# A change to a kernel

A Trainium2 kernel in raw Bass. Each change is traced through the code before it is run; then its result is given, and at the end why.

## The inputs

From the reference program:

~~~python
D_MODEL = 2048
BATCH = 1
SEQ = 256
DEPTH = 2
HEAD_DIM = 64
A_Q_HEADS = D_MODEL // (2 * HEAD_DIM)
A_KV_HEADS = 2
A_WINDOW = 128
B_HEADS = D_MODEL // (2 * HEAD_DIM)
C_HEADS = D_MODEL // HEAD_DIM
C_PAIRS = ((128, 1), (512, 4), (2048, 16))
BLOCK = 128
D_FF = ((8 * D_MODEL // 3 + 255) // 256) * 256
N_EVEN = (DEPTH + 1) // 2
N_ODD = DEPTH // 2
EVEN_IN = (A_Q_HEADS + 2 * A_KV_HEADS + 3 * B_HEADS) * HEAD_DIM
EVEN_OUT = (A_Q_HEADS + B_HEADS) * HEAD_DIM
ODD_IN = 3 * C_HEADS * HEAD_DIM
ODD_OUT = C_HEADS * HEAD_DIM
RMS_EPS = 1e-6
kernel_name = 'hybrid_swa_sink_stickbreak_dilated'
_drawn_inputs = setup_inputs
def setup_inputs(seed: int = 0) -> dict:
    key = jax.random.key(seed)
    ks = jax.random.split(key, 15)
    def normal(k, shape, scale):
        return jax.random.normal(k, shape, jnp.float32) * scale
    out_scale = (2.0 * DEPTH) ** -0.5
    return {
        'x': normal(ks[0], (BATCH, SEQ, D_MODEL), 1.0),
        'attn_norm': 1.0 + normal(ks[1], (DEPTH, D_MODEL), 0.1),
        'ffn_norm': 1.0 + normal(ks[2], (DEPTH, D_MODEL), 0.1),
        'even_w_in': normal(ks[3], (N_EVEN, D_MODEL, EVEN_IN), D_MODEL ** -0.5),
        'even_q_norm': 1.0 + normal(ks[4], (N_EVEN, HEAD_DIM), 0.1),
        'even_k_norm': 1.0 + normal(ks[5], (N_EVEN, HEAD_DIM), 0.1),
        'even_sinks': normal(ks[6], (N_EVEN, A_Q_HEADS), 0.5),
        'even_w_out': normal(ks[7], (N_EVEN, EVEN_OUT, D_MODEL), EVEN_OUT ** -0.5 * out_scale),
        'odd_w_in': normal(ks[8], (N_ODD, D_MODEL, ODD_IN), D_MODEL ** -0.5),
        'odd_q_norm': 1.0 + normal(ks[9], (N_ODD, HEAD_DIM), 0.1),
        'odd_k_norm': 1.0 + normal(ks[10], (N_ODD, HEAD_DIM), 0.1),
        'odd_w_out': normal(ks[11], (N_ODD, ODD_OUT, D_MODEL), ODD_OUT ** -0.5 * out_scale),
        'ffn_w_gate': normal(ks[12], (DEPTH, D_MODEL, D_FF), D_MODEL ** -0.5),
        'ffn_w_up': normal(ks[13], (DEPTH, D_MODEL, D_FF), D_MODEL ** -0.5),
        'ffn_w_down': normal(ks[14], (DEPTH, D_FF, D_MODEL), D_FF ** -0.5 * out_scale),
    }
def setup_inputs(seed=0):
    import zlib
    import numpy as np
    out = dict(_drawn_inputs(seed))
    spreads = {}
    factors = {'even_q_norm': 6.21,
     'even_k_norm': 5.646,
     'even_sinks': 23.683,
     'odd_q_norm': 4.162,
     'odd_k_norm': 4.096}
    for name, (base, spread) in spreads.items():
        noise = np.random.default_rng([zlib.crc32(name.encode()), seed]).standard_normal(out[name].shape)
        drawn = base * np.exp(spread * noise) if base else spread * noise
        out[name] = __import__('jax').numpy.asarray(drawn.astype(out[name].dtype))
    for name, factor in factors.items():
        out[name] = (out[name] * factor).astype(out[name].dtype)
    return out
~~~

## The kernel

This version passes the check below. Parts that the changes do not touch are left out, as marked.

~~~python
from contextlib import ExitStack, contextmanager
import numpy as np
import concourse.bass as bass
from concourse import mybir
F32 = mybir.dt.float32
F32R = mybir.dt.float32r
U16 = mybir.dt.uint16
ALU = mybir.AluOpType
ACT = mybir.ActivationFunctionType
AX_X = mybir.AxisListType.X
P = 128
HD = 64
GROUP = 8
NB = 512
CHUNK = 4 * NB
HALF = CHUNK // 2
RAW = 4
SPLIT = 4
AHEAD = 3
# ... lines 20 to 38 stand in the diff
        out.append(at + 2)
        at += len(PARTS[of])
    return out, at
# ... lines 42 to 46 left out
class Count:
    def __init__(self):
        self.c, self.per, self.i = 0, 0, None
    def past(self, n):
        return self.i is not None or self.c >= n
    def value(self, more=0, unit=1):
        at = (self.c + more) * unit
        return at if self.i is None else self.i * (self.per * unit) + at
    def slot(self, ring, more=0):
        assert self.per % ring == 0
        return (self.c + more) % ring
    def turn(self, ring, more=0, plus=0, unit=1):
        at = ((self.c + more) // ring + plus) * unit
# ... lines 60 to 62 left out
        self.half = Count()
        self.chunk = Count()
        self.made = Count()
        self.raw = Count()
        self.up = Count()
        self.sums = Count()
        self.mix = Count()
        self.direct = Count()
        self.ffn = Count()
        self.silu = Count()
        self.form = Count()
# ... lines 74 to 82 left out
        self.pair = Count()
        self.hT = Count()
        self.kt = Count()
        self.sets = [Count(), Count()]
    @contextmanager
    def loop(self, eng, rounds, sets=(0, 0), **per):
        known = {"half": self.half, "chunk": self.chunk, "made": self.made, "raw": self.raw, "up": self.up,
                 "sums": self.sums, "mix": self.mix, "silu": self.silu, "direct": self.direct, "norm": self.norm, "qkT": self.qkT, "pair": self.pair,
                 "hT": self.hT, "kt": self.kt}
        every = [(v, per.get(k, 0)) for k, v in known.items()] + list(zip(self.sets, sets))
        start = [v.c for v, _ in every]
        with eng.Fori(0, rounds) as i:
            for v, k in every:
                v.i, v.per = (i, k) if k else (None, 0)
            yield i
            for (v, k), c in zip(every, start):
                assert v.c in (c, c + k), (v.c, c, k)
                v.i, v.c, v.per = None, c + rounds * k, 0
def steps_at(slots, k):
    at, pairs, lag = slots
# ... lines 103 to 126 left out
    for j, (at, merge) in enumerate(CHAINS_A):
# ... lines 128 to 130 left out
    at = 4 * g
# ... lines 132 to 142 left out
def make_constants(n_a, n_c):
# ... lines 144 to 151 left out
    parts = {
        "b_keep": keep,
        "b_mask": np.where(keep, 0.0, NEG),
        "ident": np.eye(P),
        "tri": np.where(q >= k, -1.0, 0.0),
        "ones": np.full((P, P), -1.0),
# ... lines 158 to 160 left out
    bias = np.stack([np.float32(2.0 ** (-8.0 * (h + 1) / n)) * -np.maximum(dist, 0.0) + mask for h, n, mask in masked])
    bias = bias.reshape(len(masked) // 2, 2, P, S384).transpose(0, 2, 1, 3)
    return np.concatenate([v.astype(np.float32) for v in parts.values()], 1), \
        {n: v.shape[1] for n, v in parts.items()}, bias.astype(np.float32)
def decoder_kernel(nc, widths, x_in, attn_norm, ffn_norm, even_w_in, even_q_norm, even_k_norm, even_sinks,
                   even_w_out, odd_w_in, odd_q_norm, odd_k_norm, odd_w_out, w_gate, w_up, w_down,
                   consts, bias_in, out):
    _, SEQ, D = x_in.shape
    FF = w_gate.shape[2]
    MT = SEQ // P
    KT = D // P
    JB = D // NB
    XQ = 3
    FB = FF // NB
    FK = FF // P
# ... lines 176 to 180 left out
    OFF, at = {}, 0
    for name, width in widths.items():
        OFF[name] = at
        at += width
    BIG = ("b_keep", "b_mask", "tri", "ones")
    CONSTS = len(widths) - 1 - len(BIG) + 8 + 1
# ... lines 187 to 193 stand in the diff
            return stack.enter_context(nc.sbuf_tensor(name, shape, dt))
        def sem(name):
            return ctx.enter_context(nc.semaphore(name))
        sb("to_2k", [P, 480], F32)
        raw = sb("raw", [P, RAW, CHUNK], F32)
        w_hi = sb("w_hi", [P, SPLIT, HALF], F32R)
        w_lo = sb("w_lo", [P, SPLIT, HALF], F32R)
# ... lines 201 to 207 stand in the diff
            silu_g = sb("silu_g", [P, MT, NB], F32, s1)
            hid = sb("hid", [P, MT, NB], F32, s1)
            words = sb("words", [P, 2, MT, NB], U16, s1)
# ... lines 211 to 219 stand in the diff
        k_nat = sb("k_nat", [P, MT, NB], F32)
        v_nat = sb("v_nat", [P, MT, NB], F32)
        qT = sb("qT", [P, 4, SEQ], F32)
        kT = sb("kT", [P, 4, SEQ], F32)
# ... lines 224 to 227 left out
        p_buf = sb("p_buf", [P, 2, S384], F32)
        t_buf = sb("t_buf", [P, 2, S384], F32)
        with ExitStack() as s3:
            p_words = sb("p_words", [P, 2, 2, 2, S384], U16, s3)
# ... lines 232 to 242 stand in the diff
        c = {n: sb(n, [P, w], F32) for n, w in widths.items()}
        ident = c["ident"]
# ... lines 245 to 266 left out
        down_formed, down_fhi, down_flo = sem("down_formed"), sem("down_fhi"), sem("down_flo")
        x_summed, form_made, fhi_ready, flo_ready = sem("x_summed"), sem("form_made"), sem("fhi_ready"), sem("flo_ready")
        direct_free, one_out, mix_made, mix_two, mixed, gated = sem("direct_free"), sem("one_out"), sem("mix_made"), sem("mix_two"), sem("mixed"), sem("gated")
# ... lines 270 to 280 left out
        acc_free = [sem(f"acc_free{i}") for i in range(2)]
        gainT_done = sem("gainT_done")
        gains_ready = sem("gains_ready")
        x_ready = sem("x_ready")
# ... lines 285 to 310 left out
        words_ready = sem("words_ready")
# ... lines 312 to 318 left out
        wordsT_loaded = sem("wordsT_loaded")
        hT_ready = sem("hT_ready")
# ... lines 321 to 333 left out
        result_ready = sem("result_ready")
# ... lines 335 to 379 left out
        def walk(eng, e):
# ... lines 381 to 441 left out
            def block(acc_set, src=(xT_hi, xT_lo), extra=None, first=False, added=None, then="plain"):
                x0 = n.xT.c // JB * JB if n.xT.c % JB else n.xT.c - JB
                for k in range(8):
# ... lines 445 to 447 left out
                    if extra:
                        extra(k)
            def residual(banks):
                e.residual(banks)
                n.x.c += 1
# ... lines 453 to 466 stand in the diff
                if step == JB:
                    e.rms()
# ... lines 469 to 521 left out
            def feed_forward(layer):
# ... lines 523 to 544 left out
                def stage_high(q):
                    e.stage_high(q)
                def stage_low(q):
                    e.stage_low(q)
                    n.kt.c += 1
                def make_sums(step, since, more):
                    e.sums(step, since, more)
                    if step == 2:
                        n.sums.c += 1
                def eights(ks, ahead, extra, stop=False, held=False):
                    kinds = 2 * len(ks) * ("pair",) + ahead
                    for i in range(2 * len(ks)):
                        kt = 2 * ks[0] + i
                        half(hi=kinds[i + AHEAD], lo=kinds[i + AHEAD - 1], kt=kt, start=kt == 0, held=held and kt == 0,
# ... lines 559 to 565 stand in the diff
                            e.direct_out(1, 1)
# ... lines 567 to 603 stand in the diff
                    kinds = [kind for v in of for kind in PARTS[v]] + AHEAD * ["pair" if p == 0 else "plain"]
                    for q, what in enumerate(of):
                        for i in range(len(PARTS[what])):
# ... lines 607 to 629 left out
                            for v in sevens:
# ... lines 631 to 633 left out
                                if to in (-5, -4, -3):
                                    since = begin[v] - 2 - max([begin[u] + len(PARTS["seven"]) for u in sevens if u < v], default=0)
# ... lines 636 to 638 left out
                                if to == -2:
                                    e.form_low()
                                    n.form.c += 1
                            if stages:
                                stage_low(following % DOWN_PAIRS)
# ... lines 644 to 654 stand in the diff
                    if layer == 0:
                        turn_early(h - FIRST_TURN)
                    if 0 <= after < 4:
                        for i in ((0,), (1,), (2, 3), (4, 5))[after]:
                            e.mix_last(i)
                        if after == 3:
# ... lines 661 to 672 stand in the diff
                    down_residual(3)
            e.begin()
# ... lines 675 to 788 left out
        def _(sp):
# ... lines 790 to 800 left out
            def pair_chunk(layer, k, cols, halves, freed, of=(w_gate, w_up)):
                sp.wait_ge(lo_ready, n.half.value(-freed))
                s, u = n.chunk.slot(RAW), n.up.slot(RAW)
                dst = raw[:, s, :].rearrange("p (t w n) -> p w t n", t=2, w=2)
                rows = slice(2 * k * P, (2 * k + 2) * P)
                for w, loaded in ((1, raw_loaded[s]), (0, up_loaded[u])):
                    sp.dma_start(dst[:, w, :, :],
                                 of[1 - w][layer][rows, cols[1 - w]].rearrange("(t p) n -> p t n", p=P)).then_inc(loaded, 16)
                n.chunk.c += 1
                n.up.c += 1
                n.half.c += halves
# ... lines 812 to 838 left out
            def turn_weights():
                turned.c += 1
                b = (turned.c - 1) % 2
                sp.wait_ge(p_split, turned.c)
                if turned.c > 2:
                    sp.wait_ge(pt_merged, 2 * (turned.c - 2))
                sp.dma_start_transpose(p_wordsT[:, b, :, :, :].rearrange("p w h (k q) -> p (w h k) q", q=P),
                                       p_words[:, b, :, :, :].rearrange("p w h k -> p (w h k)")
                                       ).then_inc(p_turned[b], 16)
# ... lines 848 to 854 stand in the diff
                n.hT.c += 1
            def load_bias(s):
                if s >= 2:
                    sp.wait_ge(max_made, s - 1)
                sp.dma_start(bias[:, s % 2, :, :], bias_in[s]).then_inc(bias_loaded[s % 2], 16)
            def after(turns, chunks):
                return {k: turns[c] for k, c in chunks if c in turns}
            def out_projection(w, turns={}):
                for which in (range(3), [3]):
                    for j in range(JB):
                        first = 3 * j if len(which) == 3 else 12 + j
                        columns(w, slice(j * NB, (j + 1) * NB), which,
                                after(turns, [(k, first + i) for i, k in enumerate(which)]))
            def feed_forward(layer):
                columns(w_gate[layer], slice(0, NB), after={1: lambda: turn_x(0), 2: lambda: turn_x(1), 3: lambda: turn_x(2)})
# ... lines 870 to 891 stand in the diff
            first = even_w_in[0].rearrange("(c t p) n -> c p t n", t=2, p=P)
            def half_load(h, loaded):
                sp.dma_start(raw[:, h // 2, (h % 2) * HALF:(h % 2 + 1) * HALF].rearrange("p (t n) -> p t n", t=2),
                             first[h][:, :, 0:NB]).then_inc(loaded, 16)
# ... lines 896 to 950 left out
                pool.tensor_tensor(rstd[:, :], msq[:, :], c["half"][:, 0:MT], ALU.pow).then_inc(rstd_ready, 1)
# ... lines 952 to 954 left out
                pool.tensor_tensor(hrstd[:, 0:w], hsum[:, 0:w], c["half"][:, 0:w], ALU.pow).then_inc(hrstd_ready, 1)
# ... lines 956 to 974 left out
        def _(act):
# ... lines 976 to 1100 left out
            def attend(what, j, gone, kind, kt0, slope, kv, scored=None):
# ... lines 1102 to 1129 left out
                if what == "score":
# ... lines 1131 to 1133 left out
                    for b in range(2):
                        for m, (lo, hi) in enumerate(((0, P), (P, S384))):
                            last = act.activation(p_buf[:, b, lo:hi], s_buf[:, b, lo:hi], ACT.Exp,
                                                  bias=nmax[:, b, m:m + 1], accum_out=den[:, b, m:m + 1])
# ... lines 1138 to 1150 left out
            def gate(acc_set, banks):
# ... lines 1152 to 1154 left out
                if n.sets[1].past(1):
                    act.wait_ge(acc_free[1], n.sets[1].value())
                for m in range(MT):
                    last = act.activation(silu_g[:, m, :], banks[m][:, :], ACT.Silu, scale=rstd[:, m:m + 1])
                last.then_inc(acc_free[acc_set], 1)
# ... lines 1160 to 1170 stand in the diff
                    act.activation(hid[:, 0, :], work[2][:, :], ACT.Copy)
                if i == 1:
                    act.wait_ge(half_used, n.half.value(1))
# ... lines 1174 to 1183 stand in the diff
                    m = i // 2 - 1
                    act.wait_ge(mixed, n.mix.value(unit=MT) + m + 1)
                    act.activation(silu_g[:, m, :], silu_g[:, m, :], ACT.Silu, scale=rstd[:, m:m + 1]).then_inc(gated, 1)
            def mix_last(i):
                n = e.n
                if i == 0:
                    act.wait_ge(mix_two, n.mix.value())
                    act.wait_ge(half_used, n.half.value(-1))
                    act.activation(shared[:, 0, :], one_g, ACT.Copy).then_inc(one_out, 1)
# ... lines 1193 to 1208 stand in the diff
        @block.vector
        def _(dve):
            def split(kind="plain"):
# ... lines 1212 to 1215 left out
                dve.wait_ge(hi_ready, n.made.value(1))
# ... lines 1217 to 1219 left out
            def make_sums(step, since, more):
                n = e.n
                assert (n.raw.c + more) % 2 == 0
                chunk = raw[:, n.raw.slot(2 * RAW, more) // 2, :].rearrange("p (b n) -> p b n", n=NB)
                if step == 0:
                    dve.wait_ge(lo_ready, n.made.value(-since))
                    dve.wait_ge(flo_ready, n.ffn.value())
                    dve.wait_ge(raw_loaded[n.raw.slot(2 * RAW, more) // 2], n.raw.turn(2 * RAW, more, plus=1, unit=16))
                    dve.wait_ge(up_loaded[n.up.slot(2 * RAW, more) // 2], n.up.turn(2 * RAW, more, plus=1, unit=16))
                    dve.tensor_tensor(sums[:, 2:4, :], chunk[:, 1:3, :],
                                      chunk[:, 0:1, :].broadcast_to([P, 2, NB]), ALU.add).then_inc(sums_made, 1)
                else:
                    dve.wait_ge(sums_made, n.sums.value(unit=3) + step)
                    out, a, b = ((1, sums[:, 2, :], chunk[:, 2, :]), (0, sums[:, 1, :], chunk[:, 3, :]))[step - 1]
                    dve.tensor_tensor(sums[:, out, :], a, b, ALU.add).then_inc(sums_made, 1)
            def x_forms(k):
                n = e.n
                done = n.ffn.value()
# ... lines 1238 to 1260 stand in the diff
                    dve.wait_ge(half_used, n.half.value(-i - 1))
                    dve.wait_ge(direct_free, n.direct.value(unit=4))
                    dve.wait_ge(one_out, n.mix.value(1))
                    dve.tensor_tensor(shared[:, 0, :], shared[:, 0, :], six, ALU.subtract).then_inc(mix_made, 1)
                    dve.tensor_tensor(silu_g[:, 0, :], one_g, silu_g[:, 0, :], ALU.add).then_inc(mixed, 1)
                if i == 2:
                    dve.wait_ge(mix_made, made + 1)
                    dve.tensor_tensor(shared[:, 1, :], shared[:, 0, :], five, ALU.add).then_inc(mix_made, 1)
                if i == 3:
                    dve.wait_ge(mix_made, made + 2)
                    dve.tensor_tensor(silu_g[:, 1, :], shared[:, 1, :], silu_g[:, 1, :], ALU.add).then_inc(mixed, 1)
                if i == 5:
# ... lines 1273 to 1280 stand in the diff
                    dve.wait_ge(mix_two, n.mix.value(1))
                    dve.wait_ge(sumsq_ready, n.rms.value(unit=JB))
                    xs = x[:, :, j * NB:(j + 1) * NB]
                    last = dve.tensor_tensor(xs, (silu_g, hid)[i - 7][:, :, :], xs, ALU.add)
                    last.then_inc(result_ready if final else x_ready, MT if final else 1)
                elif i == 7:
                    dve.wait_ge(mix_two, n.mix.value(1))
                    dve.wait_ge(gated, n.silu.value(unit=MT) + MT)
                    for m in range(MT):
                        last = dve.scalar_tensor_tensor(out=hid[:, m, :], in0=hid[:, m, :], scalar=rstd[:, m:m + 1],
                                                        in1=silu_g[:, m, :], op0=ALU.mult, op1=ALU.mult)
                    last.then_inc(acc_free[1], 1)
            def mix_last(i):
                n = e.n
                made = n.mix.value(unit=2)
                first, second = (x[:, :, j * NB:(j + 1) * NB] for j in (2, 3))
# ... lines 1297 to 1383 left out
            def xT_low(gain, j, needs, pair):
                for t in range(0 if e.n.xT.c else 2, 4):
                    kt = 4 * j + t
                    if t % 2 == 0:
                        dve.wait_ge(xhi_ready, e.n.xT.value(unit=2) + t // 2 + 1)
                    last = dve.scalar_tensor_tensor(
                        out=xT_lo[:, kt, :], in0=xT_banks(j, pair)[t // 2][:, (t % 2) * SEQ:(t % 2 + 1) * SEQ],
                        scalar=gains[:, gain * KT + kt:gain * KT + kt + 1], in1=xT_hi[:, kt, :].bitcast(F32),
                        op0=ALU.mult, op1=ALU.subtract)
                last.then_inc(xT_ready, 1)
# ... lines 1394 to 1491 left out
            def partial(banks, j):
# ... lines 1493 to 1495 left out
                for m in range(MT):
                    xs = x[:, m, j * NB:(j + 1) * NB]
                    last = dve.tensor_tensor(xs, banks[m][:, :], xs, ALU.add)
                last.then_inc(acc_free[j % 2], 1)
            def residual(banks):
# ... lines 1501 to 1505 left out
                for m in range(MT):
                    xs = x[:, m, j * NB:(j + 1) * NB]
                    last = dve.tensor_tensor(xs, banks[m][:, :], xs, ALU.add)
                last.then_inc(x_ready, 1)
            def down_residual(j, behind):
# ... lines 1511 to 1514 left out
                for m in range(MT):
# ... lines 1516 to 1519 left out
                    xs = x[:, m, j * NB:(j + 1) * NB]
                    last = dve.tensor_tensor(xs, work[2 * (j - 2) + m], xs, ALU.add)
                    if final:
                        last.then_inc(result_ready, 1)
                if not final:
                    last.then_inc(x_ready, 1)
            def up(acc_set, banks):
                n = e.n
# ... lines 1528 to 1556 stand in the diff
                dve.tensor_tensor(stage_lo[:, s:s + 2, :], hT[:, 2 * q:2 * q + 2, :],
                                  stage_hi[:, s:s + 2, :].bitcast(F32), ALU.subtract).then_inc(slo_ready, 1)
            def make_forms(step, q):
                n = e.n
# ... lines 1561 to 1568 stand in the diff
                    dve.wait_ge(down_formed, made + 1)
                    dve.tensor_tensor(down_forms[:, 3, :], down_forms[:, 2, :], b1, ALU.add).then_inc(down_formed, 1)
                if step == 2:
                    dve.wait_ge(down_formed, made + 2)
                    dve.tensor_tensor(down_forms[:, 0, :], b0, down_forms[:, 3, :], ALU.subtract).then_inc(down_formed, 1)
# ... lines 1574 to 1587 stand in the diff
        def _(pe):
            scored_soft = Count()
# ... lines 1590 to 1602 left out
            def seven_part(part, f, layer, first, last, closes, staged, begins):
                n = e.n
                s = n.half.slot(SPLIT)
# ... lines 1606 to 1612 stand in the diff
                wh, wl = ([w[:, s, i * NB:(i + 1) * NB] for i in range(2)] for w in (w_hi, w_lo))
                pe.wait_ge(lo_ready, n.half.value(1))
                if part == 0:
                    if staged is None:
                        pe.wait_ge(flo_ready, layer + 1)
                    else:
                        pe.wait_ge(down_flo, n.form.value())
                        pe.wait_ge(slo_ready, n.taken.value(1))
# ... lines 1621 to 1630 stand in the diff
                    three(work[1], *xs[1][1], wh[0], wl[0], False, closes)
                    done = three(six, *fs[3], wh[1], wl[1], first, last)
                if part == 3:
# ... lines 1634 to 1797 left out
def kernel(**inputs):
# ... lines 1799 to 1803 left out
    consts, widths, bias = make_constants(inputs['even_sinks'].shape[1], inputs['x'].shape[2] // HD)
    arrays, args = {}, []
    for name, a in [(name, inputs[name]) for name in _INS] + [('consts', consts), ('bias', bias)]:
        a = _np.ascontiguousarray(a)
        arrays[f"in_{name}_dram"] = a
        args.append(nc.dram_tensor(f"in_{name}_dram", a.shape, _mybir.dt.from_np(a.dtype), kind="ExternalInput").ap())
    args.append(nc.dram_tensor("out_0_dram", inputs['x'].shape, _mybir.dt.float32, kind="ExternalOutput").ap())
# ... lines 1811 to 1813 left out
~~~

## The check

Each version is built for the chip and then run in the instruction-level simulator with its race detector on. The run must end, and the outputs must be finite and agree with the reference within bounds. A version can fail by a data race, a semaphore race, a deadlock, NaN or inf, wrong values, a read of memory that it has not written, or a refusal by the build. The simulator fills memory that was never written with NaN and refuses most reads of bytes that still belong to an earlier tile.

## Change 1, to the kernel above

~~~diff
--- before.py
+++ after.py
@@ -20,19 +20,20 @@
 EPS = 1e-6
 NEG = -1e30
 S384 = 3 * P
-BODY = ("seven", "eight", "eight", "seven", "eight", "eight", "eight", "eight")
+BODY = ("seven", "eight", "seven", "eight", "eight", "eight", "seven", "eight")
 PARTS = {"seven": ("two", "one", "sums_a", "sums_b"), "eight": ("pair", "pair"), "last": ("first", "second")}
 KINDS = tuple(kind for of in BODY for kind in PARTS[of])
-FIRST_K = 4
-SEVENS = tuple((FIRST_K + i) % len(BODY) for i, of in enumerate(BODY) if of == "seven")
+FIRST_K = 5
+SEVENS = tuple(sorted((FIRST_K + i) % len(BODY) for i, of in enumerate(BODY) if of == "seven"))
+STAGE_K = 8
 DOWN_PAIRS = 22
-DOWN_SEVENS = ((6, 9, 12, 15, 18, 21), (10, 13, 16, 18))
+DOWN_SEVENS = ((7, 11, 14, 18, 21), (9, 12, 15, 18))
 DOWN = tuple(tuple("seven" if q in at else "last" if (p, q) == (1, DOWN_PAIRS - 1) else "eight"
                    for q in range(DOWN_PAIRS)) for p, at in enumerate(DOWN_SEVENS))
-HIDDEN_MERGE, HIDDEN_WORDS, HIDDEN_LAST = 4, 7, 11
+HIDDEN_MERGE, HIDDEN_WORDS, HIDDEN_LAST = 4, 8, 12
 STAGED = 4
 SECOND_MIX = (0, 1, 2, 4, 5, 6, 7, 9, 11)
-FIRST_TURN = 13
+FIRST_TURN = 12
 def ends_of_use(body):
     at, out = 0, []
     for of in body:
@@ -187,7 +188,7 @@
     EXTRA = len(KINDS) - 2 * len(BODY)
     HALVES = 4 + 8 * 8 + 2 * 4 * 8 + 3 * CG * 8 + 2 * (2 * FB * 8 + (FB - 1) * EXTRA
                                                     + sum(len(PARTS[of]) for half in DOWN for of in half))
-    assert DOWN_PAIRS == FK // 2 and DOWN[0][-1] == "seven" and BODY.index("seven") == 0
+    assert DOWN_PAIRS == FK // 2 and DOWN[0][-1] == "seven" and BODY[0] == "seven" and FB % 2
     BQ = AQ + 2 * AK
     with ExitStack() as ctx:
         def sb(name, shape, dt, stack=ctx):
@@ -201,7 +202,7 @@
         xT_hi = sb("xT_hi", [P, KT, SEQ], F32R)
         xT_lo = sb("xT_lo", [P, KT, SEQ], F32R)
         x = sb("x", [P, MT, D], F32)
-        stage_hi, stage_lo = (t[:, 2 * FIRST_K:2 * FIRST_K + 2 * STAGED, :] for t in (xT_hi, xT_lo))
+        stage_hi, stage_lo = (t[:, STAGE_K:STAGE_K + 2 * STAGED, :] for t in (xT_hi, xT_lo))
         with ExitStack() as s1:
             sums = sb("sums", [P, 4, NB], F32, s1)
             hT = sb("hT", [P, FK, SEQ], F32, s1)
@@ -211,9 +212,10 @@
             wordsT = sb("wordsT", [P, 2, MT, 4, P], U16, s1)
             form_hi = sb("form_hi", [P, len(SEVENS), 4, P], F32R, s1)
             form_lo = sb("form_lo", [P, len(SEVENS), 4, P], F32R, s1)
-        shared = words[:, :, :, :].rearrange("p w m n -> p (w m n)").bitcast(F32).rearrange("p (m n) -> p m n", n=NB)
-        xs_sum = sums[:, 0:2, :].rearrange("p f (t s) -> p f t s", t=2)
-        forms = sums[:, 2:4, :].rearrange("p f (c q) -> p f c q", q=P)
+            shared = sb("shared", [P, MT, NB], F32, s1)
+        xs_sum = [of.rearrange("p (t s) -> p t s", t=2) for of in (sums[:, 0, :], sums[:, 1, :], shared[:, 0, :])]
+        forms = [of.rearrange("p (c q) -> p c q", q=P) for of in (sums[:, 2, :], sums[:, 3, :], shared[:, 1, :])]
+        down_forms = silu_g[:, 0, :].rearrange("p (c q) -> p c q", q=P)
         oT_hi = sb("oT_hi", [P, KT, SEQ], F32R)
         oT_lo = sb("oT_lo", [P, KT, SEQ], F32R)
         q_nat = sb("q_nat", [P, MT, NB], F32)
@@ -232,11 +234,10 @@
         t_hi = sb("t_hi", [P, 2, S384], F32R)
         t_lo = sb("t_lo", [P, 2, S384], F32R)
         p_wordsT = sb("p_wordsT", [P, 2, 2, 2, S384], U16)
-        bias = sb("bias", [P, 2, 2, S384], F32)
         t_two = sb("t_two", [P, 2, S384], F32)
         tri_r = sb("tri_r", [P, P], F32R)
         n_wordsT = sb("n_wordsT", [P, 2, MT, 4, P], U16)
-        down_forms = n_wordsT[:, 0, :, :, :].rearrange("p m t q -> p (m t q)").bitcast(F32).rearrange("p (c q) -> p c q", q=P)
+        bias = sb("bias", [P, 2, 2, S384], F32)
         q_wordsT = q_nat[:, :, :].rearrange("p m n -> p (m n)").bitcast(U16).rearrange(
             "p (w m t q) -> p w m t q", w=2, m=MT, t=4)
         x_wordsT = (n_wordsT[:, :, :, :, :], q_wordsT)
@@ -453,14 +454,17 @@
             def down_residual(j, behind=0):
                 e.down_residual(j, behind)
                 n.x.c += 1
-            def mix(i, out=None, turning=0):
-                e.mix(i, out, turning)
+            def mix(i, out=None):
+                e.mix(i, out)
+                if i == 5:
+                    n.sets[1].c += 1
                 if out and i >= 7:
                     n.x.c += 1
+                if i == 7 and not out:
+                    n.sets[1].c += 1
+                    n.silu.c += 1
                 if i == (8 if out else 7):
                     n.mix.c += 1
-                    n.silu.c += 0 if out else 1
-                    n.sets[1].c += 1 if out else 2
             def rms(step):
                 if 0 <= step < JB:
                     e.squares(step, n.x.c - JB + step + 1)
@@ -559,7 +563,7 @@
                              first_sets=kt == 2 and not held, stop=stop and kt == KT - 1, direct_stop=not stop and kt == 2 * SEVENS[-1] - 1)
                         extra(i)
                 def seven(f):
-                    kinds = PARTS["seven"] + AHEAD * ("pair",)
+                    kinds = PARTS["seven"] + (("pair", "pair") + PARTS["seven"] if f < len(SEVENS) - 1 else AHEAD * ("pair",))
                     for i in range(len(PARTS["seven"])):
                         last = f == len(SEVENS) - 1
                         if last and i == 2:
@@ -567,37 +571,49 @@
                         half(hi=kinds[i + AHEAD], lo=kinds[i + AHEAD - 1], part=i, f=f, layer=layer, first=f == 0, last=last, closes=last)
                         if last and i in (1, 2):
                             e.direct_out(2 * i - 2, 1)
-                def sums_ahead(i):
-                    if i in (4, 5, 6):
-                        make_sums(i - 4, 7, 1 if i == 4 else 0)
-                def units(j, more):
-                    def middle(i):
-                        if i < 3:
-                            make_sums(i, 3, 1 if i == 0 else 0)
-                        if i == 2:
-                            e.hidden_words()
-                        if i >= 2 and not more:
-                            stage_high(i - 2)
-                            stage_low(i - 2)
+                def sums_far(i, since):
+                    if i in (2, 3, 4):
+                        make_sums(i - 2, since, 1 if i == 2 else 0)
+                def sums_near(i):
+                    if i == 0:
+                        for step in range(3):
+                            make_sums(step, 3, 0)
+                def take_words(w):
+                    e.hidden_words(w)
+                def take_hidden(j, w):
+                    e.hidden(j, w)
+                    if w:
+                        n.hT.c += 1
+                def first_pairs(extra, held):
+                    eights(range(SEVENS[0]), PARTS["seven"][:AHEAD], extra, held=held)
                     seven(0)
-                    eights((5, 6), PARTS["seven"][:AHEAD], middle)
+                def units(more):
+                    def between(i):
+                        sums_near(i)
+                        take_words(i)
+                        if not more:
+                            stage_high(i)
+                            stage_low(i)
                     seven(1)
+                    eights((6,), PARTS["seven"][:AHEAD], between)
+                    seven(2)
                     n.direct.c += 1
-                def take_hidden(j):
-                    e.hidden(j)
-                    n.hT.c += 1
-                def tail(j, i):
-                    if i == 0:
-                        take_hidden(j)
-                    mix(i)
-                def body_tail(j):
-                    def with_tail(i):
-                        if i < 4:
-                            tail(j, i)
-                        else:
-                            sums_ahead(i)
-                            tail(j, i)
-                    eights(range(FIRST_K), PARTS["seven"][:AHEAD], with_tail, held=True)
+                def body(j):
+                    def start(i):
+                        mix(i if i < 5 else 6)
+                        if i == 4:
+                            mix(5)
+                        sums_far(i, 5)
+                        if i in (2, 3):
+                            take_hidden(j, i - 2)
+                    def before_unit(i):
+                        sums_near(i)
+                        if i == 1:
+                            mix(7)
+                    units(True)
+                    first_pairs(start, True)
+                    eights((4,), PARTS["seven"][:AHEAD], before_unit)
+                starts = [sum(len(PARTS[v]) for v in DOWN[0][:q]) for q in range(DOWN_PAIRS)]
                 def down(p, events):
                     of, sevens, x0 = DOWN[p], DOWN_SEVENS[p], n.x.c
                     begin = [sum(len(PARTS[v]) for v in of[:q]) for q in range(DOWN_PAIRS)]
@@ -644,11 +660,12 @@
                         n.taken.c += 1
                 def first_pass(q, h, after):
                     if h < 8:
-                        mix(h, turning=1)
-                    if h % 2 == 0 and q in (HIDDEN_MERGE, HIDDEN_LAST) and n.hT.c % FB:
-                        take_hidden(n.hT.c % FB)
-                    if (q, h % 2) == (HIDDEN_WORDS, 0):
-                        e.hidden_words()
+                        mix(h)
+                    part = h - starts[q]
+                    if part < 2 and q in (HIDDEN_MERGE, HIDDEN_LAST):
+                        take_hidden(FB - 2 + (HIDDEN_MERGE, HIDDEN_LAST).index(q), part)
+                    if part < 2 and q == HIDDEN_WORDS:
+                        take_words(part)
                 def second_pass(q, h, after):
                     if h in SECOND_MIX:
                         mix(SECOND_MIX.index(h), (0, layer))
@@ -661,12 +678,14 @@
                             n.mix.c += 1
                             n.sets[0].c += 1
                             n.sets[1].c += 1
-                eights(range(FIRST_K), PARTS["seven"][:AHEAD], sums_ahead)
-                with n.loop(eng, FB - 2, half=len(KINDS), made=len(KINDS), raw=16, up=16, sums=2, mix=1, silu=1, direct=1, sets=(0, 2),
-                            hT=1) as j:
-                    units(j, True)
-                    body_tail(j)
-                units(FB - 2, False)
+                first_pairs(lambda i: sums_far(i, 5), False)
+                eights((4,), PARTS["seven"][:AHEAD], sums_near)
+                with n.loop(eng, (FB - 3) // 2, half=2 * len(KINDS), made=2 * len(KINDS), raw=32, up=32, sums=6, mix=2, silu=2, direct=2,
+                            sets=(0, 4), hT=2) as j:
+                    body(2 * j)
+                    body(2 * j + 1)
+                body(FB - 3)
+                units(False)
                 down(0, first_pass)
                 down(1, second_pass)
                 if layer == 1:
@@ -848,7 +867,7 @@
                 if turned.c + 2 <= bias_in.shape[0]:
                     load_bias(turned.c + 1)
             def turn_hidden():
-                sp.wait_ge(words_ready, n.hT.value(1))
+                sp.wait_ge(words_ready, n.hT.value(1, unit=2))
                 sp.nop(nofuse=True)
                 sp.dma_start_transpose(wordsT[:, :, :, :, :].rearrange("p w m t q -> p (w m t) q"),
                                        words[:, :, :, :].rearrange("p w m n -> p (w m n)")).then_inc(wordsT_loaded, 16)
@@ -870,22 +889,29 @@
                 columns(w_up[layer], slice(0, NB))
                 ends, whole = ends_of_use(BODY)
                 begins = [at - 2 for at in ends]
+                parts = RAW * [2]
                 for k in range(FIRST_K):
-                    pair_chunk(layer, k, 2 * (slice(NB, 2 * NB),), 2, 2 * (RAW - 1))
-                with n.loop(sp, FB - 2, chunk=8, up=8, half=whole, hT=1) as j:
+                    of = BODY[k - FIRST_K]
+                    pair_chunk(layer, k, 2 * (slice(NB, 2 * NB),), len(PARTS[of]), sum(parts[-RAW:]) - 2)
+                    parts.append(len(PARTS[of]))
+                def block_of_pairs(at):
                     for i, of in enumerate(BODY):
                         k = (FIRST_K + i) % len(BODY)
                         freed = begins[i] - ends[i - RAW] + (whole if i < RAW else 0)
-                        pair_chunk(layer, k, 2 * (bass.ds(j * NB + (NB if k >= FIRST_K else 2 * NB), NB),), len(PARTS[of]), freed)
+                        pair_chunk(layer, k, 2 * (bass.ds(at + (0 if k >= FIRST_K else NB), NB),), len(PARTS[of]), freed)
                         if i == 6:
                             turn_hidden()
-                rest = [(FIRST_K + i, of, 2 * (slice((FB - 1) * NB, FB * NB),), (w_gate, w_up)) for i, of in enumerate(BODY[:FIRST_K])]
+                with n.loop(sp, (FB - 3) // 2, chunk=16, up=16, half=2 * whole, hT=2) as j:
+                    for u in range(2):
+                        block_of_pairs(j * (2 * NB) + (u + 1) * NB)
+                block_of_pairs((FB - 2) * NB)
+                rest = [(FIRST_K + i, of, 2 * (slice((FB - 1) * NB, FB * NB),), (w_gate, w_up)) for i, of in enumerate(BODY[:len(BODY) - FIRST_K])]
                 rest += [(q, of, [slice((2 * p + w) * NB, (2 * p + w + 1) * NB) for w in range(2)], (w_down, w_down))
                          for p in range(2) for q, of in enumerate(DOWN[p])]
-                parts = [2] * RAW + [len(PARTS[of]) for _, of, _, _ in rest]
+                parts = [len(PARTS[of]) for of in BODY[-RAW:]] + [len(PARTS[of]) for _, of, _, _ in rest]
                 for i, (k, of, cols, source) in enumerate(rest):
                     pair_chunk(layer, k, cols, len(PARTS[of]), sum(parts[i:i + RAW]) - 2, source)
-                    if i in (6, FIRST_K + HIDDEN_WORDS + RAW):
+                    if i in (6, len(BODY) - FIRST_K + HIDDEN_WORDS + RAW):
                         turn_hidden()
             load_x(sp, 0)
             sp.dma_start(ident[:, :], consts[:, OFF["ident"]:OFF["ident"] + P]).then_inc(gain_loaded, 16)
@@ -1160,11 +1186,29 @@
             def x_forms(k):
                 if k == 4:
                     act.wait_ge(form_made, 3 * e.n.ffn.value())
-                    act.activation(form_hi[:, :, :, :], forms, ACT.Copy).then_inc(fhi_ready, 1)
+                    for f, of in enumerate(forms):
+                        last = act.activation(form_hi[:, f, :, :], of, ACT.Copy)
+                    last.then_inc(fhi_ready, 1)
+            def hidden_words(w):
+                n = e.n
+                if w == 0:
+                    act.wait_ge(acc_free[1], n.sets[1].value())
+                    if n.hT.past(1):
+                        act.wait_ge(wordsT_loaded, n.hT.value(unit=16))
+                pairs = hid[:, :, :].rearrange("p m n -> p (m n)").bitcast(U16).rearrange("p (n w) -> p n w", w=2)
+                act.activation(words[:, w, :, :].rearrange("p m n -> p (m n)"), pairs[:, :, w], ACT.Copy).then_inc(words_ready, 1)
+            def hidden(j, w):
+                n = e.n
+                act.wait_ge(wordsT_loaded, n.hT.value(1, unit=16))
+                whole = hT[:, bass.ds(j * 4, 4), :].rearrange("p a q -> p (a q)").bitcast(U16).rearrange(
+                    "p (a m q w) -> p a m q w", a=4, m=MT, w=2)
+                for m in range(MT):
+                    last = act.activation(whole[:, :, m, :, w], wordsT[:, w, m, :, :], ACT.Copy)
+                last.then_inc(hT_ready, 1)
             def direct_out(i, more):
                 n = e.n
                 if i == 0:
-                    act.wait_ge(words_ready, n.hT.value(more))
+                    act.wait_ge(words_ready, n.hT.value(more, unit=2))
                     act.wait_ge(acc_free[1], n.sets[1].value())
                     act.wait_ge(half_used, n.half.value(-1))
                     act.activation(silu_g[:, 0, :], work[0][:, :], ACT.Copy).then_inc(direct_free, 1)
@@ -1174,10 +1218,10 @@
                     act.activation(silu_g[:, 1, :], work[1][:, :], ACT.Copy).then_inc(direct_free, 2)
                 if i == 2:
                     act.activation(hid[:, 1, :], work[3][:, :], ACT.Copy).then_inc(direct_free, 1)
-            def mix(i, out, turning):
+            def mix(i, out):
                 n = e.n
                 if i == 0:
-                    act.wait_ge(wordsT_loaded, n.hT.value(turning, unit=16))
+                    act.wait_ge(mix_two, n.mix.value())
                     act.wait_ge(half_used, n.half.value(-1))
                     act.activation(shared[:, 0, :], one_g, ACT.Copy).then_inc(one_out, 1)
                 if i in (2, 4) and out is None:
@@ -1193,16 +1237,16 @@
             def form_high():
                 n = e.n
                 act.wait_ge(down_formed, n.form.value(1, unit=3))
-                act.activation(form_hi[:, n.form.slot(2), :, :], down_forms, ACT.Copy).then_inc(down_fhi, 1)
+                act.activation(form_hi[:, n.form.slot(len(SEVENS)), :, :], down_forms, ACT.Copy).then_inc(down_fhi, 1)
             def stage_high(q):
                 n = e.n
                 s = 2 * (n.kt.c % STAGED)
-                act.wait_ge(hT_ready, n.hT.value())
+                act.wait_ge(hT_ready, n.hT.value(unit=2))
                 act.wait_ge(half_used, n.half.value(-1))
                 act.activation(stage_hi[:, s:s + 2, :], hT[:, 2 * q:2 * q + 2, :], ACT.Copy).then_inc(shi_ready, 1)
             e = Steps(begin=begin, first_tiles=first_tiles, second_high=lambda: xT_high(0, 1, None, None),
                       first_split=lambda k: split(), half=lambda hi, **w: split(hi), x_forms=x_forms,
-                      direct_out=direct_out, mix=mix, evacuate=evacuate,
+                      direct_out=direct_out, mix=mix, hidden_words=hidden_words, hidden=hidden, evacuate=evacuate,
                       evacuate_kv=evacuate_kv, xT=xT_high, squares=squares, qkT=qkT, attend=attend,
                       x_merge=x_merge, x_take=x_take, gate=gate, stage_high=stage_high, mix_last=mix_last, form_high=form_high, turn_high=lambda j: xT_high(1, j, None, 2 + j), nat_merge=nat_merge, nat_scale=nat_scale)
             walk(act, e)
@@ -1238,23 +1282,30 @@
                 if k == 0:
                     dve.wait_ge(xT_ready, n.xT.value())
                     for f, of in enumerate(SEVENS):
-                        last = dve.tensor_tensor(xs_sum[:, f, :, :], xT_hi[:, 2 * of:2 * of + 2, :].bitcast(F32),
+                        last = dve.tensor_tensor(xs_sum[f], xT_hi[:, 2 * of:2 * of + 2, :].bitcast(F32),
                                                  xT_lo[:, 2 * of:2 * of + 2, :].bitcast(F32), ALU.add)
                     last.then_inc(x_summed, 1)
                 if k == 1:
                     dve.wait_ge(x_summed, done)
-                    dve.tensor_tensor(forms[:, :, 1, :], xs_sum[:, :, 0, P:SEQ], xs_sum[:, :, 1, P:SEQ], ALU.subtract)
-                    dve.tensor_tensor(forms[:, :, 2, :], xs_sum[:, :, 0, 0:P], xs_sum[:, :, 0, P:SEQ],
-                                      ALU.subtract).then_inc(form_made, 1)
+                    for of, xs in zip(forms, xs_sum):
+                        dve.tensor_tensor(of[:, 1, :], xs[:, 0, P:SEQ], xs[:, 1, P:SEQ], ALU.subtract)
+                        last = dve.tensor_tensor(of[:, 2, :], xs[:, 0, 0:P], xs[:, 0, P:SEQ], ALU.subtract)
+                    last.then_inc(form_made, 1)
                 if k == 2:
                     dve.wait_ge(form_made, 3 * done - 2)
-                    dve.tensor_tensor(forms[:, :, 3, :], forms[:, :, 2, :], xs_sum[:, :, 1, P:SEQ], ALU.add).then_inc(form_made, 1)
+                    for of, xs in zip(forms, xs_sum):
+                        last = dve.tensor_tensor(of[:, 3, :], of[:, 2, :], xs[:, 1, P:SEQ], ALU.add)
+                    last.then_inc(form_made, 1)
                     dve.wait_ge(form_made, 3 * done - 1)
-                    dve.tensor_tensor(forms[:, :, 0, :], xs_sum[:, :, 1, 0:P], forms[:, :, 3, :], ALU.subtract).then_inc(form_made, 1)
+                    for of, xs in zip(forms, xs_sum):
+                        last = dve.tensor_tensor(of[:, 0, :], xs[:, 1, 0:P], of[:, 3, :], ALU.subtract)
+                    last.then_inc(form_made, 1)
                 if k == 5:
                     dve.wait_ge(fhi_ready, done)
-                    dve.tensor_tensor(form_lo[:, :, :, :], forms, form_hi[:, :, :, :].bitcast(F32), ALU.subtract).then_inc(flo_ready, 1)
-            def mix(i, out, turning):
+                    for f, of in enumerate(forms):
+                        last = dve.tensor_tensor(form_lo[:, f, :, :], of, form_hi[:, f, :, :].bitcast(F32), ALU.subtract)
+                    last.then_inc(flo_ready, 1)
+            def mix(i, out):
                 n = e.n
                 made, t = n.mix.value(unit=2), n.mix.value(unit=MT)
                 if i == 1:
@@ -1273,8 +1324,8 @@
                     dve.tensor_tensor(hid[:, :, :], acc_all[:, 1:2, :].broadcast_to([P, MT, NB]), hid[:, :, :],
                                       ALU.add).then_inc(acc_free[1], 1)
                 if i == 6:
-                    dve.wait_ge(acc_free[1], n.sets[1].value(1))
-                    dve.tensor_tensor(hid[:, :, :], hid[:, :, :], shared, ALU.subtract).then_inc(mix_two, 1)
+                    dve.wait_ge(acc_free[1], n.sets[1].value())
+                    dve.tensor_tensor(hid[:, :, :], hid[:, :, :], shared[:, :, :], ALU.subtract).then_inc(mix_two, 1)
                 if out is not None and i in (7, 8):
                     j, final = out[0] + i - 7, out[1] == 1
                     dve.wait_ge(mixed, t + MT)
@@ -1528,29 +1579,12 @@
                 dve.wait_ge(half_used, n.half.value())
                 dve.wait_ge(acc_free[0], n.sets[0].value())
                 if n.hT.past(1):
-                    dve.wait_ge(words_ready, n.hT.value())
+                    dve.wait_ge(words_ready, n.hT.value(unit=2))
                 for m in range(MT):
                     last = dve.scalar_tensor_tensor(out=hid[:, m, :], in0=banks[m][:, :],
                                                     scalar=rstd[:, m:m + 1], in1=silu_g[:, m, :],
                                                     op0=ALU.mult, op1=ALU.mult)
                 last.then_inc(acc_free[acc_set], 1)
-            def hidden_words():
-                n = e.n
-                dve.wait_ge(acc_free[1], n.sets[1].value())
-                if n.hT.past(1):
-                    dve.wait_ge(wordsT_loaded, n.hT.value(unit=16))
-                pairs = hid[:, :, :].rearrange("p m n -> p (m n)").bitcast(U16).rearrange("p (n w) -> p n w", w=2)
-                for w in range(2):
-                    last = dve.tensor_copy(words[:, w, :, :].rearrange("p m n -> p (m n)"), pairs[:, :, w])
-                last.then_inc(words_ready, 1)
-            def hidden(j):
-                n = e.n
-                dve.wait_ge(wordsT_loaded, n.hT.value(1, unit=16))
-                whole = hT[:, bass.ds(j * 4, 4), :].rearrange("p a q -> p (a q)").bitcast(U16).rearrange(
-                    "p (a m q w) -> p a m q w", a=4, m=MT, w=2)
-                for w in range(2):
-                    last = dve.tensor_copy(whole[:, :, :, :, w], wordsT[:, w, :, :, :].rearrange("p m a q -> p a m q"))
-                last.then_inc(hT_ready, 1)
             def stage_low(q):
                 s = 2 * (e.n.kt.c % STAGED)
                 dve.wait_ge(shi_ready, e.n.kt.value(1))
@@ -1561,8 +1595,13 @@
                 made = n.form.value(unit=3)
                 (a0, a1), (b0, b1) = ([hT[:, kt, m * P:(m + 1) * P] for m in range(MT)] for kt in (2 * q, 2 * q + 1))
                 if step == 0:
-                    dve.wait_ge(hT_ready, n.hT.value())
+                    dve.wait_ge(hT_ready, n.hT.value(unit=2))
                     dve.wait_ge(down_flo, n.form.value())
+                    dve.wait_ge(acc_free[1], n.sets[1].value())
+                    if n.x.c > 3 * JB:
+                        dve.wait_ge(result_ready, MT * (n.x.c - 3 * JB))
+                    else:
+                        dve.wait_ge(x_ready, n.x.value())
                     dve.tensor_tensor(down_forms[:, 1, :], a1, b1, ALU.subtract)
                     dve.tensor_tensor(down_forms[:, 2, :], a0, a1, ALU.subtract).then_inc(down_formed, 1)
                 if step == 1:
@@ -1574,14 +1613,14 @@
             def form_low():
                 n = e.n
                 dve.wait_ge(down_fhi, n.form.value(1))
-                dve.tensor_tensor(form_lo[:, n.form.slot(2), :, :], down_forms,
-                                  form_hi[:, n.form.slot(2), :, :].bitcast(F32), ALU.subtract).then_inc(down_flo, 1)
+                dve.tensor_tensor(form_lo[:, n.form.slot(len(SEVENS)), :, :], down_forms,
+                                  form_hi[:, n.form.slot(len(SEVENS)), :, :].bitcast(F32), ALU.subtract).then_inc(down_flo, 1)
             e = Steps(begin=begin, first_tiles=first_tiles, second_turn=lambda: xT_low(0, 1, None, None),
                       first_split=first_split, half=lambda lo, **w: split(lo), x_forms=x_forms,
                       sums=make_sums, mix=mix, evacuate_kv=evacuate_kv, xT=xT_low,
                       rms=rms, norm_a=norm_a, norm_b=norm_b, attend=attend, partial=partial,
-                      residual=residual, down_residual=down_residual, up=up, hidden_words=hidden_words,
-                      hidden=hidden, stage_low=stage_low, down_forms=make_forms, form_low=form_low, mix_last=mix_last, turn_low=lambda j: xT_low(1, j, None, 2 + j), nat_words=nat_words, key_merge=key_merge,
+                      residual=residual, down_residual=down_residual, up=up,
+                      stage_low=stage_low, down_forms=make_forms, form_low=form_low, mix_last=mix_last, turn_low=lambda j: xT_low(1, j, None, 2 + j), nat_words=nat_words, key_merge=key_merge,
                       x_words=x_words, x_merge=x_merge, x_take=x_take)
             walk(dve, e)
         @block.tensor
@@ -1606,7 +1645,7 @@
                 if staged is None:
                     his, los = ([t[:, 2 * SEVENS[f] + i, :] for i in range(2)] for t in (xT_hi, xT_lo))
                 else:
-                    f = (n.form.c - 1) % 2
+                    f = (n.form.c - 1) % len(SEVENS)
                     his, los = ([t[:, 2 * staged + i, :] for i in range(2)] for t in (stage_hi, stage_lo))
                 xs = [[(hi[:, m * P:(m + 1) * P], lo[:, m * P:(m + 1) * P]) for hi, lo in zip(his, los)] for m in range(MT)]
                 fs = [(form_hi[:, f, i, :], form_lo[:, f, i, :]) for i in range(4)]
@@ -1621,10 +1660,9 @@
                     three(work[2], *fs[0], wh[0], wl[0], False, closes)
                     done = three(work[0], *xs[0][1], wh[1], wl[1], False, closes)
                 if part == 1:
-                    if first and staged is None:
-                        pe.wait_ge(acc_free[1], n.sets[1].value(-1))
-                    elif first:
+                    if first:
                         pe.wait_ge(acc_free[1], n.sets[1].value())
+                    if first and staged is not None:
                         pe.wait_ge(xT_ready, n.xT.value())
                     done = three(one_g, *xs[0][0], wh[0], wl[0], first, last)
                 if part == 2:
~~~

### Trace

1. The diff in order.
- Constants: `BODY` gets three sevens. `FIRST_K` is 5, `SEVENS` is (3, 5, 7), `STAGE_K` is 8, and `DOWN_SEVENS` and `FIRST_TURN` move.
- Buffers: `shared` is now its own tensor. `xs_sum` and `forms` become lists over `sums` and `shared`. `down_forms` moves from `n_wordsT` to `silu_g[:, 0]`. `bias` moves behind `n_wordsT`.
- Walk: `mix` advances `sets[1]` at 5 and 7. `units`, `body`, `first_pass` and the loop of two bodies are rewritten.
- SP: chunk order, freed counts and `turn_hidden` change.
- ACT takes `hidden_words` and `hidden` from DVE. `words_ready` and `hT_ready` count 2 per block.
- DVE: `x_forms`, `mix`, `make_forms` and `form_low` change.
- PE: the form slot is modulo 3, and the `acc_free[1]` wait changes.

2. Space. FF = 5632, so FK = 44 and FB = 11. The printed members of `s1` are `sums` 8192, `hT` 45056, `silu_g`, `hid`, `words`, `wordsT` and `shared` 4096 each, and two forms of 6144: 86016 bytes. `s1` grew by 8192. The printed attention tensors that follow, with `t_hi`/`t_lo` reusing `p_words`, come to 85504 plus lines 224 to 227, which are left out. The total cannot be formed. The reorder of `bias` adds nothing to the attention side, and `shared` is followed by names that live in attention.

3. Chunk order. BODY runs k = 5, 6, 7, 0, 1, 2, 3, 4, with sevens at 5, 7 and 3. `first_pairs` does 0, 1, 2 and seven(0) = k 3. Then comes `eights((4,))`; `units` does seven(1) = k 5, k 6, seven(2) = k 7. SP's first five use `BODY[k - FIRST_K]`: eight, eight, eight, seven, eight. These match. Columns: block_of_pairs at NB (j = 0, u = 0), at 8·NB (j = 3, u = 1), then 9·NB; k < 5 takes `at + NB`, so 10·NB at the last; `rest` loads k 5 to 7 at 10·NB. Nine bodies and one final unit on both sides.

4. Loop counts. KINDS has 3·4 + 5·2 = 22; `half` is 44 per round, divisible by SPLIT 4; raw and up 32, divisible by 8; chunk 16. Sums: k 7, k 3, k 5 per body, 6 per round. `sets[1]`: two per body, 4. `mix`, `silu`, `direct`, `hT`: 2. All agree with `assert v.c in (c, c + k)`.

5. Are the freed counts right? Initially `sum(parts[-RAW:]) - 2` = 6 for k 0, the old value. For chunk k it ends two halves into chunk k - 4. In the body, `begins[i] - ends[i - RAW]` plus `whole` for i < 4 gives the same point, and `rest` starts from `BODY[-RAW:]`. No early overwrite of `raw`.

6. Sums. `sums_far` at i = 2: DVE has split index 4, so `made.value(-5)` reaches the preceding seven's sums_b. `sums_near` at i = 0: index 2, the next seven's "two", is split; -3 reaches the previous sums_b. The old code's step 2 also ran after "two", so the chunk slot with `more` 0 is that seven's. ACT needs sums_a at i = 5 of six halves, or i = 1 of two; steps end at 4 and 0. "one" is split by DVE after the three reads, so SP's wait covers them.

7. Kinds ahead. Seven(0) and seven(1) are followed by two pairs and a seven, which the new `kinds` states. Seven(2) is followed by pairs, in the body and in DOWN[0] alike.

8. `mix` no longer waits for `wordsT_loaded`. `shared` is not `words` now, so the question is the previous reader: DVE's step 6, `ALU.subtract).then_inc(mix_two, 1)`. ACT's `act.wait_ge(mix_two, n.mix.value())` orders the new copy after it. Against `x_forms`, ACT waited `form_made` for 3 per layer, past the last read of `xs_sum[2]`; DVE waited `fhi_ready` before `shared[:, 1]` can be rewritten.

9. Mix 5 is now called at i = 4, one half early. Does it read before PE closed the group? DVE already passed mix 1's `half_used, n.half.value(-i - 1)`, the end of seven(2). Mix 6 waits for `sets[1].value()`, which mix 5 has raised. Mix 7 runs in `before_unit` i = 1; PE's seven(0) needs only mix 5's increment, and `sets[1]` then counts exactly that. The banks mix reads are released by it.

10. Words. At k 6, `hidden_words(0)` waits for `acc_free[1]` including mix 7, and for the earlier `wordsT_loaded`. SP waits 2·(hT + 1). Does SP block? Its i = 6 load waits for "one" of k 7, which is split at k 6's second half, and words are issued in those two halves. ACT's `hidden` comes at start i = 2 and 3, after that. The final ones: words 9 in `units(False)`, turned at rest i = 6, taken at q 4; words 10 at q 8, turned at i = 15 (q 12), taken at q 12. Chunk q 12 waits on q 8 only, so no cycle. These q are eights, so parts 0 and 1 both occur. `wordsT` is refilled only after later `words` on ACT, which run after the earlier `hidden`.

11. Operand legality. ACT Copy of uint16 in SBUF computes in fp32, exact to 65535. `whole[:, :, m, :, w]` and `wordsT[:, w, m, :, :]` are both [P, 4, 128]. `hid` is next overwritten by ACT's own direct_out, after `words_ready` at `more` = 1, unit 2.

12. Staging. In `units(False)`, pairs 0 and 1 go to tiles 8 to 11, k 4 and 5. `half_used, n.half.value(-1)` at k 6's first half covers seven k 5. Later slots 12 to 15 follow k 7. `hT_ready` there is 18 for nine blocks.

13. `down_forms` in `silu_g[:, 0]`. First form for q 7 begins at half 14 - 6 = 8, after mix 7 at half 7 on DVE, with `acc_free[1]` waited. Second pass: q 9 starts at half 18, form at 12, after mix 7 at half 9 and mix 8 at 11. Does ACT's direct_out copy hit it while `form_low` for q 21 reads? ACT waits `half_used` through part 0 of q 21 (if called as in `seven`; that call in `down` is left out), and PE's part 0 waited `down_flo`. Ordered.

14. `make_forms` waits on x. With x counting 4 per residual, layer 1's first pass has 12, not above 3·JB, and takes `x_ready`; the second has 14 and waits `result_ready` 4, which mix 7 and 8 give at MT each. The start of `n.x` stands in left-out lines; if it began at 4 this would hang, but the `- 3 * JB` arithmetic matches the printed increments only from 0.

15. Forms ring: 9 forms per layer, modulo 3, same count on ACT, DVE and PE; three slots are more slack than two. `mix_last` and `turn_early` are largely left out, and their buffers cannot be checked.

16. No printed line gives a failure. The riskiest access is `down_forms` over `silu_g`, closed by `down_flo` through `half_used` and by the added `acc_free[1]` wait; the remaining doubt is the overlay of the longer `s1` with unprinted tensors. The forecast is a pass.

Verdict before the run: it passes the check (chance of passing: 73 in 100).

### Result

The version passed the check.

## Why change 1 passed

A near version failed with a data race:

~~~text
RaceCondition: Single-core race (core 0)
WRITE(silu_g) without proper synchronization with prior op READ(silu_g) which is DVE instruction #819, but this WRITE is only synchronized with DVE instructions through #817.
Prior Instruction I-6531 : DVE TensorScalarPtr wait:S[gated]>=20 out=[dt.float32@hid_set:[[1024, 128], [1, 512]]] in=[dt.float32@hid_set:[[1024, 128], [1, 512]], dt.float32@rstd_set:[[2, 128], [1, 1]], dt.float32@silu_g_set:[[1024, 128], [1, 512]]] op0=AluOpType.mult reverse0=False op1=AluOpType.mult reverse1=False apply_transpose=False is_tensor_scalar_addr=False is_scalar_tensor_tensor=True is_tensor_tensor_scan=False negate_second_output=False 
[cut]
~~~

From that version to this one:

~~~diff
--- before.py
+++ after.py
@@ -1598,4 +1598,9 @@
                     dve.wait_ge(hT_ready, n.hT.value(unit=2))
                     dve.wait_ge(down_flo, n.form.value())
+                    dve.wait_ge(acc_free[1], n.sets[1].value())
+                    if n.x.c > 3 * JB:
+                        dve.wait_ge(result_ready, MT * (n.x.c - 3 * JB))
+                    else:
+                        dve.wait_ge(x_ready, n.x.value())
                     dve.tensor_tensor(down_forms[:, 1, :], a1, b1, ALU.subtract)
                     dve.tensor_tensor(down_forms[:, 2, :], a0, a1, ALU.subtract).then_inc(down_formed, 1)
~~~

The weak place is `down_forms = silu_g[:, 0, :]`. `mix(7)` without `out` reads `silu_g` on DVE as `in1` of `scalar_tensor_tensor`, and `make_forms` on the same DVE later writes `down_forms[:, 1, :]` into that memory.

The near version lacks the added waits, and the message shows the result. DVE TensorScalarPtr with `wait:S[gated]>=20` is a reader of `silu_g`, #819, while the write is synchronized only through #817. `gated` 20 is MT times the tenth plain mix: nine bodies plus the one `first_pass` makes at h = 7. The write is cut from the message; the repair adds waits only ahead of the writes of `make_forms` step 0, and with them the error is gone.

In this version `dve.wait_ge(acc_free[1], n.sets[1].value())` is the first of the added waits. `mix(7)` ends with `last.then_inc(acc_free[1], 1)`, and the walk raises `n.sets[1].c` for it, so the count includes that increment. The second pass differs: `mix` 7 with `out` reads `silu_g` and signals `x_ready` or `result_ready`, so the two branch waits cover that read.

The deciding rule, that DVE program order alone does not order this write after the read, comes from the message together with the repair, since the message as shown does not name the writer. The Trainium skill measures only read-after-write on one engine as unsafe, so whether this write-after-read harms a chip is not run.

The trace in hindsight. The forecast was right. Step 13 decided it: it put `down_forms` after mix 7 with `acc_free[1]` waited; step 14 took the x waits. Step 14's "x counting 4 per residual" holds for a residual stage, not for one call: `residual` adds 1, and its 12 and 14 hold from a start of 0. Step 8 is incomplete: `fhi_ready` covers ACT's read only, while DVE's own later read of the forms is covered by the `flo_ready` wait in `make_sums`. Steps 13 and 14 rested on left-out lines: the half at which `make_forms` is called, the `direct_out` call in `down`, and the start of `n.x`. The pass settles the space of step 2 and, in the simulator, the feared hang of step 14. Step 15's `mix_last` and `turn_early` raised no error.

To carry over. When a scratch tile is moved onto a buffer that the same engine read shortly before, find a semaphore wait covering each last reader, in every pass that reaches the write; program order on DVE does not satisfy the checker.
